# A change to a kernel

A Trainium2 kernel in raw Bass. Each change is traced through the code before it is run; then its result is given, and at the end why.

## The inputs

From the reference program:

~~~python
D_MODEL = 1024
BATCH = 1
SEQ = 512
DEPTH = 1
HEAD_DIM = 64
N_ATTN_HEADS = 8
N_KV_GROUPS = 2
HEADS_PER_GROUP = N_ATTN_HEADS // N_KV_GROUPS
ATTN_WIDTH = N_ATTN_HEADS * HEAD_DIM
CONV_WIDTH = D_MODEL - ATTN_WIDTH
KV_WIDTH = N_KV_GROUPS * HEAD_DIM
N_BRANCH = 3
CMP_BLOCK = 32
CMP_STRIDE = 16
CMP_HIDDEN = 4 * HEAD_DIM
SEL_BLOCK = 64
SEL_TOPK = 16
WINDOW = 512
Q_BLOCK = 128
CONV_K = 3
D_FF = 4 * D_MODEL
IN_WIDTH = ATTN_WIDTH + 6 * KV_WIDTH + N_BRANCH * N_ATTN_HEADS + 3 * CONV_WIDTH
EPS = 1e-6
NEG = -1e30
FORCE_BONUS = 1e4
CHUNK = 64
N_MOD = 6
M_HEADS = 4
M_QK_DIM = 128
M_V_DIM = 256
M_QK_WIDTH = M_HEADS * M_QK_DIM
M_V_WIDTH = M_HEADS * M_V_DIM
CONV_WIDTH_2 = 4
A_HEADS = 8
Q_LORA = 384
KV_LORA = 256
QK_NOPE = 128
QK_ROPE = 64
V_HEAD = 128
A_V_WIDTH = A_HEADS * V_HEAD
ROPE_THETA = 10000.0
N_BRANCHES = 2
IN_SIZES = (M_QK_WIDTH, M_QK_WIDTH, M_V_WIDTH, M_V_WIDTH, M_HEADS, M_HEADS,
            Q_LORA, KV_LORA, QK_ROPE, N_BRANCHES * D_MODEL)
def setup_inputs(seed=0):
    out = dict(first_inputs(seed))
    for name, value in second_inputs(seed + 1).items():
        if name != "x":
            out[name + "_2"] = value
    return out
def setup_inputs(seed=0):
    import zlib
    import numpy as np
    out = dict(_drawn_inputs(seed))
    spreads = {}
    factors = {'g_q': 7.37,
     'g_k': 8.0,
     'b_cmp1': 8.0,
     'b_cmp2': 7.417,
     'g_out': 3.832,
     'g_ffn_norm': 3.667,
     'mod_b_2': 4.92,
     'norm1_g_2': 8.0,
     'conv_w_2': 2.841,
     'conv_b_2': 200.0,
     'igate_b_2': 200.0,
     'fgate_b_2': 7.639,
     'q_norm_g_2': 8.0,
     'kv_norm_g_2': 8.0,
     'w_uq_2': 4.741,
     'norm2_g_2': 7.352,
     'b_group_2': 7.872,
     'b_router_2': 26.764,
     'final_norm_g_2': 21.048}
    for name, (base, spread) in spreads.items():
        noise = np.random.default_rng([zlib.crc32(name.encode()), seed]).standard_normal(out[name].shape)
        drawn = base * np.exp(spread * noise) if base else spread * noise
        out[name] = __import__('jax').numpy.asarray(drawn.astype(out[name].dtype))
    for name, factor in factors.items():
        out[name] = (out[name] * factor).astype(out[name].dtype)
    return out
~~~

## The kernel

This version passes the check below. Parts that the changes do not touch are left out, as marked.

~~~python
from contextlib import ExitStack
import concourse.bass as bass
import numpy as np
from concourse import mybir
F32 = mybir.dt.float32
F32R = mybir.dt.float32r
I32 = mybir.dt.int32
ALU = mybir.AluOpType
ACT = mybir.ActivationFunctionType
AX = mybir.AxisListType
P = 128
T = 512
D = 1024
NT = T // P
KT = D // P
PC = 256
PIECE = KT * PC
# ... lines 18 to 29 left out
def ffn_pieces():
    return [(n, r, j) for r in range(FQ) for n in ("up", "down") for j in range(4)]
# ... lines 32 to 35 left out
NE = 32
NEG_ = 4
EG = NE // NEG_
BS = 64
OVER = 16
NBLK = NE + OVER
AHEAD = 4
WE = 3 * PIECE
NSLOT = 7
WS = 4
# ... lines 46 to 62 left out
def columns(fields):
# ... lines 64 to 67 left out
    out["_"] = (0, at)
# ... lines 69 to 72 left out
TAB3 = columns([("dec", 32), ("iota", NBLK), ("thr", 8), ("tok", 2 * NT), ("iota_r", BS), ("iota_b", NBLK + 2), ("final_g", D)])
TAB3_N = TAB3["final_g"][0]
SMW = columns([("gl", KT * 24)])
SMW2 = columns([("if", KT * 8), ("gr", KT * 36)])
TAB2 = columns([("cos", NT * 32), ("sin", NT * 32), ("causal", T), ("chunk", T)])
CON = columns([("ident", P), ("tri", P), ("one", 1), ("mhalf", 1)])
BIAS = columns([("alibi", NH * T), ("cmpb", NT * NH * 32), ("cmpm", NT * 32)])
# ... lines 80 to 82 left out
def plan_groups():
# ... lines 84 to 106 left out
    for r in range(FQ):
        for j in range(4):
            g += [("up", (r * 4 + j) * 2 + f, "a") for f in range(2)]
# ... lines 110 to 112 left out
        for j in range(4):
            if j % 2:
                g += [("down", (r * 2 + j // 2) * 4 + t, "v") for t in range(NT)]
# ... lines 116 to 156 left out
    g += [("cnt", 0, "v"), ("rank", 0, "v"), ("pstart", 0, "v"), ("slots", 0, "v")]
    return g
GROUPS = plan_groups()
GIDX = {(w, i): n for n, (w, i, _) in enumerate(GROUPS)}
GRING = 3
ATTENTION_BANKS = ("qr", "down", "om", "vm", "wout")
def bank_plan():
    where, before, last, ring = [], [], {}, 0
    for n, (what, i, _) in enumerate(GROUPS):
# ... lines 166 to 171 left out
        before.append(last.get(b))
        last[b] = n
    return where, before
WHERE, BEFORE = bank_plan()
def last_groups():
    out = {}
    for p in first_pieces() + ffn_pieces() + [("mod", m) for m in range(MOD_PIECES)] + mixer_pieces():
# ... lines 179 to 194 left out
        elif k == "down":
# ... lines 196 to 212 left out
def build(nc, x, wp, par_d, con_d, smw_d, bias_d, par2_d, smw2_d, tab2_d, tab3_d, wexp, out):
    with ExitStack() as ctx:
# ... lines 215 to 217 left out
        def S(name):
            if name not in sems:
                sems[name] = ctx.enter_context(nc.semaphore(name))
            return sems[name]
        X = sb("X", NT * D)
        raw = sb("raw", 2 * PIECE)
        par = sb("par", PAR["_"][1])
        con = sb("con", CON["_"][1])
        smh, sml = sb("smh", SMW2["_"][1], F32R), sb("sml", SMW2["_"][1], F32R)
        st = sb("st", 384)
        with ExitStack() as early:
            third = early.enter_context(nc.sbuf_tensor("third", [P, 2 * PIECE], F32R))
            early.enter_context(nc.sbuf_tensor("below_keys", [P, 12416 - 2 * PIECE], F32))
# ... lines 231 to 235 left out
        with ExitStack() as dense:
            def part(name, n, dt=F32R):
                return dense.enter_context(nc.sbuf_tensor(name, [P, n], dt))
            wh, wl = part("wh", 2 * PIECE), part("wl", 2 * PIECE)
            Hh, Hl = part("Hh", KT * T), part("Hl", KT * T)
            Yh, Yl = part("Yh", KT * T), part("Yl", KT * T)
        dn_w = [sb(f"dn_w{i}", PIECE) for i in range(4)]
        gu_h, gu_l, gu_y, gu_z = (sb(n, 2 * PIECE) for n in ("gu_h", "gu_l", "gu_y", "gu_z"))
        smw = arena[:, 0:SMW["_"][1]]
        smw2 = arena[:, 0:SMW2["_"][1]]
        x_spill = nc.dram_tensor("x_spill", (P, NT * D), F32).ap()
        Xv = X[:, :].rearrange("p (t n) -> p t n", t=NT)
        def AR(a, n):
            return arena[:, a:a + n]
# ... lines 250 to 271 left out
        cw = gu_z[:, PIECE:2 * PIECE]
# ... lines 273 to 300 left out
        mraw = AR(4096, 2 * PIECE)
# ... lines 302 to 362 left out
        chunk = AR(10752, 512)
        cosT = AR(12288, 128).rearrange("p (t n) -> p t n", t=NT)
        sinT = AR(12416, 128).rearrange("p (t n) -> p t n", t=NT)
        kr2 = AR(12544, 512).rearrange("p (t u n) -> p t u n", t=NT, u=2)
        ropet = AR(13056, 256)
        kn = AR(11264, 4096).rearrange("p (h n) -> p h n", h=AH)
        SP3 = AR(15360, 1024).rearrange("p (r n) -> p r n", r=2)
        PT3 = AR(16384, 1024).rearrange("p (r n) -> p r n", r=2)
        qrr = AR(15360, 2048).rearrange("p (t n) -> p t n", t=NT)
        ya = AR(17408, 1024)
        va = Xv
        Ch, Cl = Yhv, Ylv
        tga = AR(16384, 1024).rearrange("p (r n) -> p r n", r=2)
        tba = AR(15360, 1024).rearrange("p (r n) -> p r n", r=2)
        g1row = AR(13824, 1024)
# ... lines 378 to 383 stand in the diff
        wgu = [AR(3 * PIECE, 2 * PIECE), gu_y[:, :], gu_z[:, :], AR(PIECE, 2 * PIECE), gu_h[:, :], gu_l[:, :], X[:, :]]
        wdn = [AR(5 * PIECE, PIECE), AR(0, PIECE)] + [dn_w[n][:, :] for n in (1 - last, 3 - last, last, 2 + last)] + [raw[:, PIECE:2 * PIECE]]
        xgT = AR(12288, 1024).rearrange("p (u k n) -> p u k n", u=2, k=KT)
        g2row = AR(13312, 512)
# ... lines 388 to 394 stand in the diff
            return AR(at[0] - n, n)
        def v3(n):
            return AT(NT * n).rearrange("p (t n) -> p t n", t=NT)
        Lg, gsh, gex, okey = v3(36), v3(4), v3(4), v3(4)
        oh_g, insh, key8, oh1, oh2, d2 = v3(4), v3(8), v3(8), v3(8), v3(8), v3(8)
        gmx, gsum, pg, km, m1, m2, e2 = (AT(NT) for _ in range(7))
        slots = AT(8)
        ing4 = AT(NT * 32)
        A1, A2, Sl, Tmp = v3(32), v3(32), v3(32), v3(32)
        assert at[0] >= 14848 + 1024
        w1c, w2c = AT(NT), AT(NT)
        cntc, nbc, pend = AT(1), AT(1), AT(1)
        nb8 = AT(8)
        triex = AT(32)
        ps64 = AT(32)
        own64 = AT(32)
        cmpe = AT(OVER)
        bexpf = AT(OVER)
        dst_r, dst_b = AT(8), AT(8)
        dst_ri = AT(8).bitcast(I32)
        place = AR(12288, 8 * BS).rearrange("p (c n) -> p c n", c=8)
        block_tok = AR(12288 + 8 * BS, 8 * (NBLK + 2)).rearrange("p (c n) -> p c n", c=8)
        bexp_i = AT(OVER).bitcast(I32)
        slot_i = AT(NBLK + AHEAD).bitcast(I32)
        pair_i = AT(NBLK + AHEAD).bitcast(I32)
        slot_f = AT(NBLK + AHEAD)
        second = AT(8)
# ... lines 422 to 427 stand in the diff
        tanhg, acth = (AR(14848 + n, 512)[BS:P].rearrange("p (u n) -> p u n", u=2) for n in (0, 512))
        def half_rows(v):
            return slice(BS * (v // 2), BS * (v // 2) + BS)
        def xg(v):
            return raw[half_rows(v), (v % 2) * D:(v % 2 + 1) * D]
        r12 = AR(0, 8192).rearrange("p (t k n) -> p t k n", t=NT, k=2)
        ssf, msf, rsf = AT(NT), AT(NT), AT(NT)
        ssf2 = AT(NT)
        weight_diag = AR(14848, 4 * P).rearrange("p (t k n) -> p t k n", t=2, k=2)
        G = [ctx.enter_context(nc.psum_tensor(f"G{i}", [P, 512], F32)) for i in range(GRING)]
        SA = [ctx.enter_context(nc.psum_tensor(f"SA{i}", [P, 512], F32)) for i in range(2)]
        PB = [ctx.enter_context(nc.psum_tensor(f"PB{i}", [P, 512], F32)) for i in range(2)]
        OB = ctx.enter_context(nc.psum_tensor("OB", [P, 512], F32))
        BANKS = G + SA + PB
        TABLES = dict(smw=16, bias=32, second_tables=64, causal=80, cos=96, chunk=112, tab3=128, final_g=144)
# ... lines 443 to 456 left out
        def split_pair(s):
            if s == THIRD:
                return third[:, 0:PIECE], third[:, PIECE:2 * PIECE]
            a = ((s + (s > THIRD)) % 2) * PIECE
            return wh[:, a:a + PIECE], wl[:, a:a + PIECE]
        def held_until(s):
            return None if s == THIRD else s - 3 if THIRD < s <= THIRD + 2 else s - 2
        def raw_slot(p):
            if p[0] == "mod":
                n, slot = p[1], mraw[:, (p[1] % 2) * PIECE:(p[1] % 2 + 1) * PIECE]
                return slot, S(f"mod_loaded{n % 2}"), n // 2 + 1
            n = SPL[p]
            return raw[:, (n % 2) * PIECE:(n % 2 + 1) * PIECE], S(f"raw_loaded{n % 2}"), n // 2 + 1
        def wait_raw(eng, p):
            slot, loaded, count = raw_slot(p)
            eng.wait_ge(loaded, 16 * count)
            return slot
        units = [(ty, q, h) for ty in range(2) for q in range(NT) for h in range(NH)]
        munits = [(h, q) for h in range(MH) for q in range(NT)]
        aunits = [(q, h) for q in range(NT) for h in range(AH)]
        MIXED_AT = {9: (0, 1), 12: (2, 3), 17: (4, 5)}
        M0, A0 = len(units), len(units) + len(munits)
        MSCALE = 0.25 * 128 ** -0.5
        ASCALE = 192 ** -0.5
        def bc4(a):
            return a.unsqueeze(3).to_broadcast([P, NT, NEG_, EG])
        XT = [G[0], G[1]]
        GU, AB = [G[2], SA[0]], [SA[1], PB[0]]
        YB = [PB[1], OB]
        TILE_BANKS = {1: SA, 2: [G[0], G[1]]}
        def xg_count(b):
            return 16 * (b // AHEAD) + 16
# ... lines 489 to 496 stand in the diff
        @block.sync
        def _(sp):
            def expert_gu(b):
                sp.dma_start(wgu[b % NSLOT], wexp[b, :, 0:2 * PIECE]).then_inc(S(f"gu_loaded{b % NSLOT}"), 16)
            def expert_dn(b):
                sp.dma_start(wdn[b % NSLOT], wexp[b, :, 2 * PIECE:WE]).then_inc(S(f"down_loaded{b % NSLOT}"), 16)
            def x_tile(t):
                sp.dma_start(Xv[:, t:t + 1, :], x.rearrange("(t p) n -> p t n", p=P)[:, t:t + 1, :]).then_inc(S(f"tile_loaded{t}"), 16)
            sp.dma_start(con[:, :], con_d).then_inc(S("con_loaded"), 16)
            x_tile(0)
            x_tile(1)
            sp.dma_start(par[:, :], par_d).then_inc(S("par_loaded"), 16)
            x_tile(2)
            x_tile(3)
            for n, p in enumerate(ORDER):
                if p[0] == "mod":
                    if p[1] == 0:
                        sp.wait_ge(S("ss_attn"), 1)
                        wait_group(sp, "wo", 0)
                    if p[1] >= 2:
                        sp.wait_ge(S("mod_summed"), p[1] - 1)
                elif SPL[p] >= 2:
                    sp.wait_ge(S("low_split"), SPL[p] - 1)
                if p == ("ga", 2):
                    sp.wait_ge(S("scores_ready"), A0 + len(aunits))
                    sp.wait_ge(S("score_biased"), A0 + len(aunits))
                    expert_gu(0)
                    expert_dn(0)
                slot, loaded, _ = raw_slot(p)
                sp.dma_start(slot, wp[n]).then_inc(loaded, 16)
                if n == 0:
                    sp.dma_start(smw, smw_d).then_inc(S("tables_loaded"), 16)
                if p == ("om", 0):
                    wait_freed(sp, "mod", MOD_PIECES - 1)
                    wait_group(sp, "down", 0)
                    sp.dma_start(par[:, 0:PAR2["_"][1]], par2_d).then_inc(S("tables_loaded"), 16)
                    sp.dma_start(smw2, smw2_d).then_inc(S("tables_loaded"), 16)
                if p == ("qk", 0):
                    sp.wait_ge(S("act_scaled"), 2)
                    sp.wait_ge(S("dve_scaled"), 2)
                    sp.dma_start(x_spill, X[:, :]).then_inc(S("x_spilled"), 16)
                if p == ("vm", 0):
                    sp.wait_ge(S("h2_low"), 2 * NT)
                    sp.wait_ge(S("qk_done"), 8)
                    sp.dma_start(causal, tab2_d[:, 256:768]).then_inc(S("tables_loaded"), 16)
                if p == ("qr",):
                    wait_freed(sp, "bm", 7)
                    sp.wait_ge(S("kr_normed"), 1)
                    sp.dma_start(AR(12288, 256), tab2_d[:, 0:256]).then_inc(S("tables_loaded"), 16)
# ... lines 546 to 552 left out
                if p == ("cmp", 1, 1):
                    wait_group(sp, "cmp1", 0)
                    sp.dma_start(AR(0, BIAS["_"][1]), bias_d).then_inc(S("tables_loaded"), 16)
# ... lines 556 to 574 left out
            wait_group(sp, "gr", 0)
            expert_gu(5)
            for v in range(2):
                sp.wait_ge(S(f"xg_loaded{v}"), 16)
            expert_dn(6)
            sp.wait_ge(S("x_spilled"), 32)
            expert_gu(6)
            for b in range(NE - NSLOT):
                sp.wait_ge(S("up_ready"), b + 1)
                expert_gu(b + NSLOT)
                sp.wait_ge(S("y_ready"), b + 1)
                expert_dn(b + NSLOT)
            sp.wait_ge(S("bexp_ready"), 1)
            blocks = sp.value_load(nblk_i[0:1, :], min_val=0, max_val=OVER)
            with sp.Fori(0, OVER // WS) as i:
# ... lines 590 to 609 stand in the diff
            for t in range(NT):
                sp.wait_ge(S("out_ready"), t + 1)
                parts = [slice(0, 512), slice(512, D)] if t == NT - 1 else [slice(0, D)]
                for n, part in enumerate(parts):
                    sp.wait_ge(S("out_ready"), t + n + 1)
                    sp.dma_start(out[t * P:(t + 1) * P, part], Xv[:, t, part]).then_inc(S("stored"), 16)
            sp.wait_ge(S("stored"), 16 * NT + 16)
        @block.gpsimd
        def _(pool):
            c = [0]
            def own(ins):
                c[0] += 1
                ins.then_inc(S("pool_step"), 1)
                pool.wait_ge(S("pool_step"), c[0])
            def low(p):
                s = SPL[p]
                pool.wait_ge(S("high_split"), s + 1)
                whole, (high, low_) = wait_raw(pool, p), split_pair(s)
                high = high.bitcast(F32)
                for q in range(4):
                    part = slice(q * (PIECE // 4), (q + 1) * (PIECE // 4))
# ... lines 631 to 644 left out
            for t in range(NT):
                pool.wait_ge(S("x_squared"), t + 1)
                rstd_of(rstd[:, t:t + 1], ms[:, t:t + 1], ss[:, t:t + 1], 1, D).then_inc(S("x_rstd"), 1)
            for n, p in enumerate(sp_list[:5]):
                low(p)
                if n == 2:
                    pool.wait_ge(S("smh_done"), 1)
                    pool.tensor_tensor(sml[:, 0:SMW["_"][1]], smw, smh[:, 0:SMW["_"][1]].bitcast(F32), ALU.subtract).then_inc(S("sml_done"), 1)
# ... lines 653 to 682 left out
            rstd_of(rstd, ms, ss, NT, D).then_inc(S("rstd_x"), 1)
# ... lines 684 to 687 left out
            for t in range(NT):
# ... lines 689 to 691 left out
                for q in ((0, 1), (2,), (3,), ())[t]:
                    part = slice(q * (PIECE // 4), (q + 1) * (PIECE // 4))
# ... lines 694 to 700 left out
                rstd_of(rstd2[:, t:t + 1], ms2[:, t:t + 1], ss2[:, t:t + 1], 1, D).then_inc(S("rstd_x"), 1)
# ... lines 702 to 704 left out
            for p in sp_list[NB1 + 1:NC3]:
                low(p)
            for p in sp_list[NC3:NC3 + 3]:
                low(p)
            pool.wait_ge(S("ss_c"), 1)
            own(pool.tensor_scalar(msc[:, 0:4], ssc[:, 0:4], 1.0 / CQ, EPS, ALU.mult, ALU.add))
            own(pool.tensor_scalar(msc[:, 4:8], ssc[:, 4:8], 1.0 / CKV, EPS, ALU.mult, ALU.add))
            pool.tensor_tensor(rsc, msc, mhalf.to_broadcast([P, 8]), ALU.pow).then_inc(S("heads_rstd"), 1)
            for p in sp_list[NC3 + 3:]:
                low(p)
            pool.wait_ge(S("ss_x"), 5)
            pool.wait_ge(S("ss_last"), 3)
            rstd_of(rstd2, ms2, ss2, NT, D).then_inc(S("rstd_x"), 1)
            pool.wait_ge(S("slot_idx_ready"), 1)
            pool.wait_ge(S("xn_stored"), 16)
# ... lines 720 to 729 stand in the diff
                if b < NE:
                    pool.wait_ge(S("xt_ready"), b + 1)
# ... lines 732 to 738 stand in the diff
                for v in range(WS):
                    with pool.If(WS * i + v < blocks):
                        b = NE + WS * i + v
                        pool.wait_ge(S("xt_ready"), b + 1)
                        pool.tensor_copy(idxc[0:BS, v:v + 1], slot_i[0:BS, bass.ds(b + AHEAD, 1)]).then_inc(S("idx_ready"), 1)
                        pool.tensor_copy(idxp[:, v:v + 1], pair_i[:, bass.ds(b, 1)]).then_inc(S("idx_ready"), 1)
                        pool.wait_ge(S("idx_ready"), 2 * (WS * i + v) + 2)
                        pool.sem_inc(S("gather_turn"), 1)
# ... lines 747 to 755 stand in the diff
                    own(pool.tensor_tensor(ssf[:, t:t + 1], ssf[:, t:t + 1], ssf2[:, t:t + 1], ALU.add))
                own(pool.tensor_scalar(msf[:, t:t + 1], ssf[:, t:t + 1], 1.0 / D, EPS, ALU.mult, ALU.add))
                pool.tensor_tensor(rsf[:, t:t + 1], msf[:, t:t + 1], mhalf, ALU.pow).then_inc(S("rstd_f"), 1)
        @block.scalar
        def _(act):
            c = [0]
            def own(ins):
                c[0] += 1
                ins.then_inc(S("act_step"), 1)
                act.wait_ge(S("act_step"), c[0])
            sp_list = split_pieces()
            def high(s):
                if s >= len(sp_list):
                    return
                if s >= 2 and s != THIRD:
# ... lines 771 to 786 left out
            for t in range(NT):
                act.wait_ge(S(f"tile_loaded{t}"), 16)
# ... lines 789 to 796 left out
            act.activation(smh[:, 0:SMW["_"][1]], smw, ACT.Copy).then_inc(S("smh_done"), 1)
# ... lines 798 to 893 left out
            for r in range(FQ):
                for j in range(4):
                    high(s)
                    s += 1
                    for f in range(2):
                        i = (r * 4 + j) * 2 + f
                        b = wait_group(act, "up", i)
# ... lines 901 to 903 left out
                        free_group(ins, "up", i)
                        e, n = freed_count(GIDX["up", i])
# ... lines 906 to 912 left out
            for t in range(NT - 1):
                wait_freed(act, "down", 28 + t)
# ... lines 915 to 1084 left out
            for i in range(2):
                b = wait_group(act, "g2r", i)
                r = slice(BS * i, BS * i + BS)
# ... lines 1088 to 1109 left out
            def turned_copy(b):
# ... lines 1111 to 1113 left out
                act.activation(actf[:, b % 2, :], AB[b % 2][:, 0:2 * BS], ACT.Copy).then_inc(S("act_copied"), 1)
            for b in range(NE):
# ... lines 1116 to 1120 left out
                act.activation(tanhg[:, b % 2, :], GU[b % 2][0:BS, 0:256], ACT.Tanh, scale=0.5).then_inc(S("tanh_ready"), 1)
            turned_copy(NE - 1)
            act.wait_ge(S("bexp_ready"), 1)
            blocks = act.value_load(nblk_i[0:1, :], min_val=0, max_val=OVER)
            with act.Fori(0, OVER // WS) as i:
                for v in range(WS):
                    b, u = NE + WS * i + v, v % 2
                    with act.If(WS * i + v < blocks):
                        act.wait_ge(S("up_ready"), b + 1)
                        act.wait_ge(S("tanh_free"), b - 1)
                        act.activation(tanhg[:, u, :], GU[u][0:BS, 0:256], ACT.Tanh, scale=0.5).then_inc(S("tanh_ready"), 1)
                        act.wait_ge(S("act_turned"), b + 1)
                        act.wait_ge(S("y_ready"), b - 1)
                        act.activation(actf[:, u, :], AB[u][:, 0:2 * BS], ACT.Copy).then_inc(S("act_copied"), 1)
            for t in range(NT):
                if t in TILE_BANKS:
                    act.wait_ge(S("tile_summed"), t)
                    act.activation(r12[:, t, 0, 0:512], TILE_BANKS[t][0][:, :], ACT.Square, accum_out=ssf[:, t:t + 1])
                    act.activation(r12[:, t, 0, 512:D], TILE_BANKS[t][1][:, :], ACT.Square, accum_out=ssf2[:, t:t + 1]).then_inc(S("ss_f"), 1)
                else:
                    act.wait_ge(S("x_final"), 2 if t else 1)
                    act.activation(r12[:, t, 0, :], Xv[:, t, :], ACT.Square, accum_out=ssf[:, t:t + 1]).then_inc(S("ss_f"), 1)
        @block.vector
        def _(dve):
            c = [0]
            def own(ins):
                c[0] += 1
                ins.then_inc(S("dve_step"), 1)
                dve.wait_ge(S("dve_step"), c[0])
# ... lines 1150 to 1159 left out
            def low(s):
# ... lines 1161 to 1164 left out
                for q in range(4):
                    part = slice(q * (PIECE // 4), (q + 1) * (PIECE // 4))
# ... lines 1167 to 1357 left out
            def biased(u):
# ... lines 1359 to 1363 left out
                dve.tensor_tensor_reduce(SP[:, u % 2, 0:nk], SA[u % 2][:, 0:nk], alibi[:, h, T - nk:T], -1.0, 3e38,
# ... lines 1365 to 1390 left out
            def conv_group(g):
# ... lines 1392 to 1396 left out
                if k < 4:
# ... lines 1398 to 1402 left out
                    own(dve.scalar_tensor_tensor(conv[:, f, 1:T], ctmp_u[:, 0:T - 1], cwt[:, f, 1:2], conv[:, f, 1:T], ALU.mult, ALU.add))
                    own(dve.scalar_tensor_tensor(conv[:, f, 2:T], ctmp_u[:, 0:T - 2], cwt[:, f, 0:1], conv[:, f, 2:T], ALU.mult, ALU.add))
# ... lines 1405 to 1468 left out
            for r in range(FQ):
                for j in range(4):
                    if m < MOD_PIECES:
                        mod_part(m)
                    for f in range(2):
                        i = (r * 4 + j) * 2 + f
                        wait_freed(dve, "up", i)
# ... lines 1476 to 1481 left out
                for j in range(4):
# ... lines 1483 to 1497 left out
                    for t in range(NT if j % 2 else 0):
                        i = (r * 2 + half) * 4 + t
                        xt = Xv[:, t, half * 512:(half + 1) * 512]
                        b = wait_group(dve, "down", i)
                        free_group(dve.scalar_tensor_tensor(xt, b[:, :], ms[:, t:t + 1], xt, ALU.mult, ALU.add), "down", i)
# ... lines 1503 to 1524 left out
            square_last(hraw2, ss2, "down", 31)
# ... lines 1526 to 1582 left out
            def mdecay(u):
                h, q = munits[u]
                nk = (q + 1) * P
                own(dve.tensor_tensor_reduce(Eb[:, u % 2, 0:nk], crow[:, h, 0:nk], causal[:, T - nk:T], -1.0, 3e38,
# ... lines 1587 to 1677 left out
            def abiased(u):
# ... lines 1679 to 1683 left out
                dve.tensor_tensor_reduce(SP3[:, u % 2, 0:nk], SA[u % 2][:, 0:nk], chunk[:, T - nk:T], -ASCALE, 3e38,
# ... lines 1685 to 1728 left out
            def routing_tables():
# ... lines 1730 to 1732 left out
                dve.tensor_scalar(second[:, 0:4], cols(tab3, TAB3, "tok")[:, 0:4], -8.0 * T, None, ALU.add)
                dve.tensor_scalar(second[:, 4:8], cols(tab3, TAB3, "tok")[:, 4:8], -7.0 * T, None, ALU.add)
                dve.memset(half_of[0:BS, :], 16.0 * T)
                dve.memset(half_of[BS:P, :], 16.0 * T + 1)
                dve.memset(slot_i.bitcast(F32), float(T))
# ... lines 1738 to 1798 left out
            own(dve.tensor_scalar(ps64, b[:, 0:32], float(BS), float((NE - 1) * BS), ALU.mult, ALU.add))
            dve.tensor_copy(nblkf, b[:, 33:34])
            free_group(dve.tensor_copy(pend[0:32, :], b[0:32, 32:33]), "pstart", 0)
            own(dve.tensor_tensor(own64, cols(tab3, TAB3, "iota_b")[:, 0:NE], ps64, ALU.subtract))
            own(dve.tensor_scalar(Tmp, Sl, float(BS), None, ALU.is_lt))
# ... lines 1804 to 1806 left out
            for A, k in ((A1, 0), (A2, 1)):
                own(dve.tensor_tensor(Tmp, A, Sl, ALU.mult))
                own(dve.tensor_reduce(slots[:, 4 * k:4 * k + 4].unsqueeze(2), Tmp, AX.X, ALU.add))
            own(dve.tensor_copy(dst_i[:, :], slots))
            own(dve.tensor_scalar(dst_ri[:, :], dst_i[:, :], BS - 1, None, ALU.bitwise_and))
            own(dve.tensor_copy(dst_r, dst_ri[:, :]))
            own(dve.tensor_tensor(dst_b, slots, dst_r, ALU.subtract))
            iota_b = cols(tab3, TAB3, "iota_b").unsqueeze(1).to_broadcast([P, 8, NBLK + 2])
            own(dve.tensor_tensor(block_tok, iota_b, dst_b.unsqueeze(2).to_broadcast([P, 8, NBLK + 2]), ALU.is_equal))
            own(dve.tensor_tensor(block_tok, block_tok, second.unsqueeze(2).to_broadcast([P, 8, NBLK + 2]), ALU.mult))
            dve.tensor_tensor(place, cols(tab3, TAB3, "iota_r").unsqueeze(1).to_broadcast([P, 8, BS]),
                              dst_r.unsqueeze(2).to_broadcast([P, 8, BS]), ALU.is_equal).then_inc(S("places_ready"), 1)
            b = wait_group(dve, "slots", 0)
            own(dve.tensor_scalar(slot_f[:, 0:NBLK + 2], b[:, 0:NBLK + 2], -7.0 * T, -float(T), ALU.is_ge, ALU.mult))
            dve.scalar_tensor_tensor(slot_i[:, 0:NBLK + 2], b[:, 0:NBLK + 2], 8.0 * T, slot_f[:, 0:NBLK + 2], ALU.add, ALU.add).then_inc(S("slot_idx_ready"), 1)
            free_group(dve.tensor_scalar(pair_i[:, 0:NBLK + 2], b[:, 0:NBLK + 2], 2.0, half_of, ALU.mult, ALU.add), "slots", 0)
            wait_freed(dve, "slots", 0)
            dve.tensor_scalar(cmpe[0:32, :], cols(tab3, TAB3, "iota")[0:32, 0:OVER], pend[0:32, :], None, ALU.is_ge).then_inc(S("ended_ready"), 1)
            dve.wait_ge(S("group_exp"), 1)
            own(dve.tensor_reduce(gsum.unsqueeze(2), gex, AX.X, ALU.add))
            own(dve.reciprocal(pg, gsum))
            dve.wait_ge(S("second_exp"), 1)
            own(dve.tensor_scalar(gsum, e2, 1.0, None, ALU.add))
            own(dve.reciprocal(gsum, gsum))
# ... lines 1831 to 1836 stand in the diff
            a2b = aff2.unsqueeze(2).to_broadcast([P, KT, BS])
            s2b = modv[:, 3, :].unsqueeze(2).to_broadcast([P, KT, BS])
            def scale_shift(b, u):
                dve.wait_ge(S("xt_ready"), b + 1)
                dve.tensor_tensor(xgT[:, u, :, :], XT[u][:, :].rearrange("p (k n) -> p k n", k=KT), a2b, ALU.mult).then_inc(S("xt_scaled"), 1)
                dve.wait_ge(S("xt_scaled"), b + 1)
                dve.tensor_tensor(xgT[:, u, :, :], xgT[:, u, :, :], s2b, ALU.add).then_inc(S("xgT_ready"), 1)
            def gated(b, u):
                dve.wait_ge(S("tanh_ready"), b + 1)
                dve.scalar_tensor_tensor(acth[:, u, :], tanhg[:, u, :], 1.0, GU[u][0:BS, 0:256], ALU.add, ALU.mult).then_inc(S("tanh_free"), 1)
                dve.wait_ge(S("tanh_free"), b + 1)
                dve.tensor_tensor(acth[:, u, :], acth[:, u, :], GU[u][BS:2 * BS, 0:256], ALU.mult).then_inc(S("act_whole"), 1)
            def row_out(b):
                dve.wait_ge(S("y_ready"), b + 1)
                if b >= 2:
                    dve.wait_ge(S(f"y_stored{b % 2}"), 16 * (b // 2))
                dve.tensor_tensor(yb[:, b % 2, :], YB[b % 2][:, :], g2row, ALU.mult).then_inc(S("y_copied"), 1)
            for b in range(2):
                scale_shift(b, b)
            for b in range(NE):
# ... lines 1857 to 1862 left out
            row_out(NE - 1)
            dve.wait_ge(S("bexp_ready"), 1)
            blocks = dve.value_load(nblk_i[0:1, :], min_val=0, max_val=OVER)
            with dve.Fori(0, OVER // WS) as i:
                for v in range(WS):
                    b, u = NE + WS * i + v, v % 2
                    with dve.If(WS * i + v < blocks):
# ... lines 1870 to 1873 left out
                        dve.wait_ge(S(f"y_stored{u}"), 16 * (NE // 2) + 32 * i + 16 * (v // 2))
                        dve.tensor_tensor(yb[:, u, :], YB[u][:, :], g2row, ALU.mult).then_inc(S("y_copied"), 1)
# ... lines 1876 to 1879 left out
            dve.wait_ge(S("tables_loaded"), TABLES["final_g"])
            dve.wait_ge(S("x_back"), 32)
            def final(t):
                dve.wait_ge(S("rstd_f"), t + 1)
                if t in TILE_BANKS:
                    for half in range(2):
                        part = slice(half * 512, (half + 1) * 512)
                        ins = dve.scalar_tensor_tensor(Xv[:, t, part], TILE_BANKS[t][half][:, :], rsf[:, t:t + 1], final_g[:, part], ALU.mult, ALU.mult)
                elif t == NT - 1:
                    for half in range(2):
                        part = slice(half * 512, (half + 1) * 512)
                        ins = dve.scalar_tensor_tensor(Xv[:, t, part], Xv[:, t, part], rsf[:, t:t + 1], final_g[:, part], ALU.mult, ALU.mult)
                        if half == 0:
                            ins.then_inc(S("out_ready"), 1)
                else:
# ... lines 1895 to 1903 stand in the diff
            summed_here(3)
            final(1)
            final(2)
            final(3)
        @block.tensor
        def _(pe):
            done = [0]
            def group(what, i):
                n = GIDX[what, i]
                assert n == done[0], (what, i, n, done[0])
                done[0] += 1
                return opened(what, i)
            def opened(what, i):
                n = GIDX[what, i]
                if BEFORE[n] is not None:
# ... lines 1919 to 1932 left out
            def wide_rows(what, p, i0, part, act=None, ready=None, whole=False, before=None):
                h, l = act or (Hhv, Hlv)
                a, b = (w.rearrange("p (k n) -> p k n", n=512) for w in weights(p))
                for t in range(NT):
                    if before is not None:
                        before(t)
# ... lines 1939 to 1954 left out
            def rows(what, p, act=None, kts=range(KT), names=None, tps=range(2), first=False):
# ... lines 1956 to 1987 left out
            def narrow_turned(what, src, n):
                wait_freed(pe, what, 0)
                bank = group(what + "T", 0)
# ... lines 1991 to 1993 left out
            rows("kcvc", ("kcvc",), first=True)
            for tp in range(2):
                rows("ksvs", ("ksvs",), tps=(tp,))
# ... lines 1997 to 1999 left out
            rows("kwvw", ("kwvw",))
            for j in range(2):
                rows(("q", j), ("q", j))
# ... lines 2003 to 2147 left out
            wide_rows("wo", ("wo", 1), 4, 1, act=(Yhv, Ylv), whole=True, before=attention_turned)
# ... lines 2149 to 2161 left out
            for r in range(FQ):
                for j in range(4):
                    a, b = (w.rearrange("p (k n) -> p k n", n=PC) for w in weights(("up", r, j)))
                    for f in range(2):
                        bank = group("up", (r * 4 + j) * 2 + f)
# ... lines 2167 to 2175 left out
                for j in range(4):
                    wide_rows("down", ("down", r, j), (r * 2 + j // 2) * 4, j % 2, act=(Yhv, Ylv), ready=8 * r if j < 2 else None)
# ... lines 2178 to 2189 left out
            wide_rows("om", ("om", 0), 0, 0, before=between)
            wide_rows("om", ("om", 1), 0, 1, before=lambda t: pe.wait_ge(S("h2_low"), NT + t + 1))
# ... lines 2192 to 2422 left out
            def hold(n):
                for _ in range(n):
# ... lines 2425 to 2444 left out
            bank = group("slots", 0)
            for c in range(8):
                for u in range(2):
                    ins = pe.matmul(bank[BS * u:BS * u + BS, 0:NBLK + 2], place[:, c, :], block_tok[:, c, :], start=c == 0, stop=c == 7)
# ... lines 2449 to 2451 left out
            wait_freed(pe, "slots", 0)
            def gate_up(b, u, s):
                wg = wgu[s].rearrange("p (j k n) -> p j k n", j=2, k=KT)
                for k in range(KT):
                    for j in range(2):
                        ins = pe.matmul(GU[u][BS * j:BS * j + BS, 0:256], xgT[:, u, k, :], wg[:, j, k, :], start=k == 0, stop=k == KT - 1)
                ins.then_inc(S("up_ready"), 1)
            def down(b, u, s):
                wd = wdn[s].rearrange("p (k n) -> p k n", k=2)
                for k in range(2):
                    for half in range(2):
                        ins = pe.matmul(YB[u][BS * half:BS * half + BS, :], actf[:, u, k * BS:(k + 1) * BS], wd[:, k, half * 512:(half + 1) * 512],
                                        start=k == 0, stop=k == 1)
                ins.then_inc(S("y_ready"), 1)
            def rows_turned(u, v, first):
                for k in range(KT):
                    args = XT[u][:, k * BS:(k + 1) * BS], xg(v)[:, k * P:(k + 1) * P], ident[half_rows(v), half_rows(v)]
                    ins = first(*args) if k == 0 else pe.transpose(*args)
                ins.then_inc(S("xt_ready"), 1)
            def act_turned(u, first):
                for f in range(2):
                    args = AB[u][:, f * BS:(f + 1) * BS], acth[:, u, f * P:(f + 1) * P], ident[BS:P, BS:P]
                    ins = first(*args) if f == 0 else pe.transpose(*args)
                ins.then_inc(S("act_turned"), 1)
            def turn_and_down(b):
# ... lines 2477 to 2482 left out
                if b + 3 < NE + 2:
                    rows_of(b + 3)
                pe.wait_ge(S(f"down_loaded{b % NSLOT}"), slot_count(b))
# ... lines 2486 to 2488 left out
                down(b, b % 2, b % NSLOT)
# ... lines 2490 to 2499 left out
            hold(3)
            for b in range(NE):
                pe.wait_ge(S("xgT_ready"), b + 1)
                pe.wait_ge(S(f"gu_loaded{b % NSLOT}"), slot_count(b))
                if b >= 2:
                    pe.wait_ge(S("act_whole"), b - 1)
                gate_up(b, b % 2, b % NSLOT)
                if b == 0:
                    rows_of(2)
                else:
                    turn_and_down(b - 1)
            turn_and_down(NE - 1)
            pe.wait_ge(S("bexp_ready"), 1)
            blocks = pe.value_load(nblk_i[0:1, :], min_val=0, max_val=OVER)
            with pe.Fori(0, OVER // WS) as i:
# ... lines 2515 to 2521 stand in the diff
                        gate_up(b, u, s)
                        pe.wait_ge(S(f"xg_loaded{(v + 2) % WS}"), xg_count(NE) + 16 * i + 16 * ((v + 2) // WS))
                        rows_turned(u, (v + 2) % WS, turned_by_matmul)
# ... lines 2525 to 2544 stand in the diff
def _kxn(w):
    k, n = w.shape
    return w.reshape(k // P, P, n).transpose(1, 0, 2).reshape(P, -1)
def _col(v):
    return v.reshape(-1, P).T
def _rows(v):
    return np.broadcast_to(v.reshape(1, -1), (P, v.size))
def _padded(a):
    return np.concatenate([a, np.zeros((P, PIECE - a.shape[1]), a.dtype)], 1)
def _piece(inp, p):
    k, c = p[0], PC
    w, w2 = inp["w_in"][0], inp["w_in_2"][0]
    first = {"kcvc": 512, "ksvs": 768, "kwvw": 1024}
    conv = {"hc": 1304, "cg": 1816, "bg": 2328}
    second = {"qk": 0, "gm": 3784, "ga": 4808}
    square = {"mod": "mod_w_2", "bm": "w_branch_m_2", "ba": "w_branch_a_2"}
    if k in ("wo", "down", "om", "vm", "wout"):
        m = {"wo": inp["w_o"][0], "down": inp["w_down"][0][p[1] * D:(p[1] + 1) * D], "om": w2[:, 2048:3072], "vm": w2[:, 1024:2048],
# ... lines 2563 to 2569 left out
    if k == "cmp":
        return _kxn(inp["w_cmp1"][0, p[1]][p[2] * D:(p[2] + 1) * D])
# ... lines 2572 to 2574 left out
    if k == "up":
# ... lines 2576 to 2579 left out
    if k in second:
        o = second[k] + p[1] * c
        return _kxn(w2[:, o:o + c])
    if k == "c3":
        latent = np.concatenate([w2[:, 3080:3784], np.zeros((D, 64), w2.dtype)], 1)
# ... lines 2585 to 2606 left out
def _constants():
    p, j = np.arange(P)[:, None], np.arange(T)[None]
    con = [np.eye(P), np.triu(np.ones((P, P))), np.ones((P, 1)), np.full((P, 1), -0.5)]
    slope = np.power(np.float32(2.0), np.float32(-8.0) * np.arange(1, NH + 1, dtype=np.float32) / NH).astype(np.float32)
    dist = (p + (T - P) - j).astype(np.float32)
    alibi = np.where(dist[:, None] >= 0, -slope[None, :, None] * dist[:, None], NEG)
    tok = np.arange(T).reshape(NT, P).T
# ... lines 2614 to 2617 left out
    ang = np.arange(T, dtype=np.float32)[:, None] * inv[None]
    tab2 = [f(ang).reshape(NT, P, 32).transpose(1, 0, 2).reshape(P, -1) for f in (np.cos, np.sin)]
    j = j - (T - P)
# ... lines 2621 to 2623 left out
_OUTS = [((1, T, D), "float32")]
def kernel(**inputs):
# ... lines 2626 to 2631 left out
    tab3 = np.concatenate([_rows(np.arange(32, 0, -1)), _rows(np.arange(NBLK)), _rows(BS * np.arange(8) + 1),
                           np.arange(T).reshape(NT, P).T, np.arange(T).reshape(NT, P).T, _rows(np.arange(BS)),
                           _rows(BS * np.arange(NBLK + 2)), _rows(inputs["final_norm_g_2"])], 1, dtype=np.float32)
    experts = [inputs[n][0].reshape(NE, -1, P, inputs[n].shape[-1]).transpose(0, 2, 1, 3).reshape(NE, P, PIECE)
               for n in ("w_expert_gate_2", "w_expert_up_2", "w_expert_down_2")]
    laid = {
# ... lines 2638 to 2641 left out
        "tab2": tab2, "tab3": tab3, "wexp": np.concatenate(experts, 2),
# ... lines 2643 to 2645 left out
    for name, a in laid.items():
        a = np.ascontiguousarray(a)
        arrays[f"in_{name}_dram"] = a
        args.append(nc.dram_tensor(f"in_{name}_dram", a.shape, mybir.dt.from_np(a.dtype), kind="ExternalInput").ap())
    out = nc.dram_tensor("out_0_dram", (T, D), F32, kind="ExternalOutput").ap()
# ... lines 2651 to 2653 left out
~~~

## The check

Each version is built for the chip and then run in the instruction-level simulator with its race detector on. The run must end, and the outputs must be finite and agree with the reference within bounds. A version can fail by a data race, a semaphore race, a deadlock, NaN or inf, wrong values, a read of memory that it has not written, or a refusal by the build. The simulator fills memory that was never written with NaN and refuses most reads of bytes that still belong to an earlier tile. The race detector takes semaphore waits and drains, with what follows from them, as order. Queue order serves between TensorE's matmuls and transposes, except in the row-tile case below; on another engine it does not order a compute instruction's write after an earlier compute instruction's read, whatever the distance. It also counts as data races, when nothing orders them, two engines on one PSUM bank and 32-partition quadrant, reads included; two matmuls from different row tiles of one tiling mode into one bank and quadrant; and two Pool instructions in which different Q7 cores both read or both write the same 16 partitions, the cores being counted from each operand's start partition. A wait on an engine's compute instruction covers its earlier compute instructions. Most reads of SBUF or PSUM bytes last written under another tensor's name are refused, padding included.

## Change 1, to the kernel above

~~~diff
--- before.py
+++ after.py
@@ -378,6 +378,7 @@
         wtmp = AR(12288, 1024).rearrange("p (r n) -> p r n", r=2)
         xn_rows = nc.dram_tensor("xn_rows", (T, D), F32).ap()
         y_rows = nc.dram_tensor("y_rows", (2 * T * 2, D // 2), F32).ap()
+        y_over = nc.dram_tensor("y_over", (2 * T * 2, D // 2), F32).ap()
         xn = raw[:, :].rearrange("p (t n) -> p t n", t=NT)
         tri_r, one_r, Aa = route[:, 0:P], route[:, P:P + 2], route[:, P + 2:2 * P + 2].rearrange("p (t n) -> p t n", t=NT)
         last = len(split_pieces()) % 2
@@ -388,7 +389,7 @@
         yb = AR(13824, D).rearrange("p (u n) -> p u n", u=2)
         tab3 = AR(14848, TAB3_N)
         at = [14848 + TAB3_N]
-        final_g = gu_h[:, 0:D]
+        final_g = AR(8192, D)
         def AT(n):
             at[0] += n
             assert at[0] <= 18560
@@ -422,6 +423,8 @@
         half_of = AT(1)
         dst_i = AT(8).bitcast(I32)
         idxc, idxp = AT(WS).bitcast(I32), AT(WS).bitcast(I32)
+        over_f = AT(8)
+        over_i = AT(8).bitcast(I32)
         nblkf = AT(1)
         nblk_i = AT(1).bitcast(I32)
         actf = AT(2 * P).rearrange("p (u n) -> p u n", u=2)
@@ -489,8 +492,8 @@
         def slot_count(b):
             return 16 * (b // NSLOT) + 16
         def over_slot(v):
-            s = (NE - WS + v) % NSLOT
-            return s, 16 * len(range(s, NE, NSLOT))
+            up, down_ = (4, 5, 2, 1)[v], (4, 5, 2, 6)[v]
+            return up, 16 * len(range(up, NE, NSLOT)), down_, 16 * len(range(down_, NE, NSLOT))
         def SPsq(f):
             return AR(10368 + 512 * (f if f < 3 else 1), 512)
         block = ctx.enter_context(nc.Block())
@@ -590,20 +593,19 @@
                 for v in range(WS):
                     with sp.If(WS * i + v < blocks):
                         e = sp.value_load(bexp_i[0:1, bass.ds(WS * i + v, 1)], min_val=0, max_val=NE - 1)
-                        s, _ = over_slot(v)
+                        s, _, sd, _ = over_slot(v)
                         sp.wait_ge(S("up_ready"), NE - WS + WS * i + v + 1)
                         sp.dma_start(wgu[s].rearrange("p (o n) -> p o n", o=1),
                                      wexp[bass.ds(e, 1), :, 0:2 * PIECE].rearrange("o p n -> p o n")).then_inc(S(f"gu_loaded{s}"), 16)
                         sp.wait_ge(S("y_ready"), NE - WS + WS * i + v + 1)
-                        sp.dma_start(wdn[s].rearrange("p (o n) -> p o n", o=1),
-                                     wexp[bass.ds(e, 1), :, 2 * PIECE:WE].rearrange("o p n -> p o n")).then_inc(S(f"down_loaded{s}"), 16)
+                        sp.dma_start(wdn[sd].rearrange("p (o n) -> p o n", o=1),
+                                     wexp[bass.ds(e, 1), :, 2 * PIECE:WE].rearrange("o p n -> p o n")).then_inc(S(f"down_loaded{sd}"), 16)
             sp.wait_ge(S("up_ready"), 28)
             sp.dma_start(X[:, :], x_spill).then_inc(S("x_back"), 16)
             sp.wait_ge(S("y_ready"), NE)
             sp.dma_start(final_g, tab3_d[:, TAB3_N:TAB3_N + D]).then_inc(S("tables_loaded"), 16)
             for u in range(2):
                 sp.wait_ge(S(f"y_stored{u}"), 16 * (NE // 2))
-            sp.wait_ge(S("over_stored"), blocks + 1)
             for t in range(NT):
                 for k in range(2):
                     sp.dma_start(r12[:, t, k, :], y_rows.rearrange("(k t p h) n -> t k p (h n)", k=2, t=NT, p=P)[t, k]).then_inc(S((f"first_picked{t}", f"tile_loaded{t}")[k]), 16)
@@ -720,10 +722,9 @@
             def gather(v, index):
                 pool.indirect_dma_start(xg(v), None, xn_rows, bass.IndirectOffsetOnAxis(ap=index, axis=0),
                                         bounds_check=T - 1, oob_is_err=False).then_inc(S(f"xg_loaded{v}"), 16)
-            def scatter(u, index):
-                pool.indirect_dma_start(y_rows, bass.IndirectOffsetOnAxis(ap=index, axis=0), yb[:, u, :], None,
+            def scatter(u, index, rows):
+                pool.indirect_dma_start(rows, bass.IndirectOffsetOnAxis(ap=index, axis=0), yb[:, u, :], None,
                                         bounds_check=4 * T - 1, oob_is_err=False).then_inc(S(f"y_stored{u}"), 16)
-            pool.sem_inc(S("over_stored"), 1)
             for b in range(AHEAD):
                 gather(b, slot_i[0:BS, b:b + 1])
             for b in range(NE + 3):
@@ -732,7 +733,7 @@
                     gather(b % AHEAD, slot_i[0:BS, b + AHEAD:b + AHEAD + 1])
                 if b >= 3:
                     pool.wait_ge(S("y_copied"), b - 2)
-                    scatter((b - 3) % 2, pair_i[:, b - 3:b - 2])
+                    scatter((b - 3) % 2, pair_i[:, b - 3:b - 2], y_rows)
             pool.wait_ge(S("bexp_ready"), 1)
             blocks = pool.value_load(nblk_i[0:1, :], min_val=0, max_val=OVER)
             with pool.Fori(0, OVER // WS) as i:
@@ -747,9 +748,15 @@
                         gather(v, idxc[0:BS, v:v + 1])
                         pool.wait_ge(S("y_copied"), b + 1)
                         pool.sem_inc(S("gather_turn"), 1)
-                        scatter(v % 2, idxp[:, v:v + 1])
+                        scatter(v % 2, idxp[:, v:v + 1], y_over)
                         pool.wait_ge(S(f"y_stored{v % 2}"), 16 * (NE // 2) + 32 * i + 16 * (v // 2) + 16)
-                        pool.sem_inc(S("over_stored"), 1)
+            for t in range(NT):
+                for k in range(2):
+                    loaded, count = ((f"first_picked{t}", 16), (f"tile_loaded{t}", 32))[k]
+                    pool.wait_ge(S(loaded), count)
+                    pool.indirect_dma_start(r12[:, t, k, :], None, y_over.rearrange("(r h) n -> r (h n)", h=2),
+                                            bass.IndirectOffsetOnAxis(ap=over_i[:, 4 * k + t:4 * k + t + 1], axis=0),
+                                            bounds_check=2 * T - 1, oob_is_err=False).then_inc(S(loaded), 16)
             for t in range(NT):
                 pool.wait_ge(S("ss_f"), t + 1)
                 if t in TILE_BANKS:
@@ -1831,6 +1838,8 @@
             own(dve.tensor_tensor(w1c, pg, gsum, ALU.mult))
             own(dve.tensor_tensor(w2c, w1c, e2, ALU.mult))
             own(dve.tensor_copy(nblk_i, nblkf))
+            own(dve.tensor_scalar(over_f, slots, float(NE * BS), 8.0 * T, ALU.is_lt, ALU.mult))
+            own(dve.scalar_tensor_tensor(over_i, second, 8.0 * T, over_f, ALU.add, ALU.add))
             dve.wait_ge(S("ended_summed"), 1)
             own(dve.tensor_scalar(bexpf, OB[:, 0:OVER], float(NE - 1), None, ALU.min))
             dve.tensor_copy(bexp_i[:, :], bexpf).then_inc(S("bexp_ready"), 1)
@@ -1895,9 +1904,9 @@
                     ins = dve.scalar_tensor_tensor(Xv[:, t, :], Xv[:, t, :], rsf[:, t:t + 1], final_g, ALU.mult, ALU.mult)
                 ins.then_inc(S("out_ready"), 1)
             def summed_here(t):
-                dve.wait_ge(S(f"first_picked{t}"), 16)
+                dve.wait_ge(S(f"first_picked{t}"), 32)
                 own(dve.scalar_tensor_tensor(Xv[:, t, :], r12[:, t, 0, :], w1c[:, t:t + 1], Xv[:, t, :], ALU.mult, ALU.add))
-                dve.wait_ge(S(f"tile_loaded{t}"), 32)
+                dve.wait_ge(S(f"tile_loaded{t}"), 48)
                 dve.scalar_tensor_tensor(Xv[:, t, :], r12[:, t, 1, :], w2c[:, t:t + 1], Xv[:, t, :], ALU.mult, ALU.add).then_inc(S("x_final"), 1)
             summed_here(0)
             final(0)
@@ -2515,7 +2524,7 @@
                 for v in range(WS):
                     b, u = NE + WS * i + v, v % 2
                     with pe.If(WS * i + v < blocks):
-                        s, before = over_slot(v)
+                        s, before, sd, before_down = over_slot(v)
                         pe.wait_ge(S("xgT_ready"), b + 1)
                         pe.wait_ge(S(f"gu_loaded{s}"), before + 16 * i + 16)
                         pe.wait_ge(S("act_whole"), b - 1)
@@ -2525,20 +2534,20 @@
                         pe.wait_ge(S("act_whole"), b + 1)
                         pe.wait_ge(S("act_copied"), b - 1)
                         act_turned(u, turned_by_matmul)
-                        pe.wait_ge(S(f"down_loaded{s}"), before + 16 * i + 16)
+                        pe.wait_ge(S(f"down_loaded{sd}"), before_down + 16 * i + 16)
                         pe.wait_ge(S("act_copied"), b + 1)
                         pe.wait_ge(S("y_copied"), b - 1)
-                        down(b, u, s)
+                        down(b, u, sd)
             pe.wait_ge(S("x_back"), 32)
             pe.wait_ge(S("diagonals_ready"), 1)
             for t, banks in TILE_BANKS.items():
                 for half in range(2):
                     pe.matmul(banks[half][:, :], ident, Xv[:, t, half * 512:(half + 1) * 512], start=True, stop=False)
             for n, (t, banks) in enumerate(TILE_BANKS.items()):
-                pe.wait_ge(S(f"first_picked{t}"), 16)
+                pe.wait_ge(S(f"first_picked{t}"), 32)
                 for half in range(2):
                     pe.matmul(banks[half][:, :], weight_diag[:, n, 0, :], r12[:, t, 0, half * 512:(half + 1) * 512], start=False, stop=False)
-                pe.wait_ge(S(f"tile_loaded{t}"), 32)
+                pe.wait_ge(S(f"tile_loaded{t}"), 48)
                 for half in range(2):
                     ins = pe.matmul(banks[half][:, :], weight_diag[:, n, 1, :], r12[:, t, 1, half * 512:(half + 1) * 512], start=False, stop=True)
                 ins.then_inc(S("tile_summed"), 1)
~~~

### Trace

1. The hunks in order.
- New DRAM tensor `y_over`, same shape as `y_rows`.
- `final_g` moves from `gu_h[:, 0:D]` to `AR(8192, D)`.
- New `over_f`, `over_i`, 8 columns each from `AT`; later `AT` offsets move by 16.
- `over_slot` returns up slots (4,5,2,1), down slots (4,5,2,6) and their counts.
- SP overflow loop: down weights go to `wdn[sd]`, `down_loaded{sd}`.
- SP: `wait_ge(over_stored, blocks + 1)` is removed before the `r12` loads.
- Pool: `scatter` takes its target; `over_stored` increments go; overflow blocks scatter into `y_over`.
- Pool: eight new indirect gathers `y_over` to `r12[:, t, k, :]`, on `first_picked{t}` and `tile_loaded{t}`.
- DVE: writes `over_f`, `over_i`; `summed_here` waits rise to 32 and 48.
- PE: slot counts follow `over_slot`; final waits rise to 32 and 48.

2. Old slots. (28+v) % 7 gave 0,1,2,3, the slots of blocks 28..31. The wait `up_ready >= NE - WS + WS*i + v + 1` is 29+v at i=0, meaning block 28+v is done with its weights.

3. New slots, last ordinary user. Slot 4: blocks 4,11,18,25. Slot 5: up to 26. Slot 2: up to 30. Slot 1: up to 29. Slot 6: up to 27. For v=0 the wait 29 covers block 25; v=1, 30 covers 26; v=2, 31 covers block 30 exactly; v=3, 32 covers 29 and, on `y_ready`, 27. At i=1, v=0 the wait is 33, which is overflow block 32, the earlier user of the slot. At i=3, v=3 it is 44, block 43, the same v at i=2. The reuse holds on every trip.

4. Counts. `range(4,32,7)` has 4 members, 64; slot 5, 64; slot 2 has 2,9,16,23,30, 80; slot 1, 80; slot 6, 64. Each equals the static loads on that semaphore, and PE waits before+16i+16 with one load per trip per slot. Each semaphore carries one DMA in flight.

5. Why those slots? `r12 = AR(0, 8192)` with PIECE = 2048. `wgu[0]` is 6144..10240, `wgu[3]` is 2048..6144, `wdn[1]` is 0..2048: all overlap `r12`. `wdn[0]` is 10240..12288. The new up slots are `gu_h`, `gu_l`, `gu_z`, `gu_y`; the down slots are three `dn_w` and, for slot 6, `raw[:, PIECE:2*PIECE]`. `xg` uses `raw` columns 0..2048 only, so `wdn[6]` is clear of it. No overflow load touches `r12`.

6. `final_g` at arena 8192..9216 is the down-free upper half of `wgu[0]`, last read by `gate_up` of block 28. The load waits `y_ready >= NE`, a PE increment later than that matmul, which covers it. It starts where `r12` ends. The move was needed because `gu_h`, slot 4, is now an overflow slot. DVE still waits `tables_loaded >= 144`, and writes and reads both go under `arena`.

7. The removed `over_stored` wait. Do the `r12` loads still follow the writes of `y_rows`? `y_rows` is now written only by the 32 ordinary scatters, 16 per parity, 256 per semaphore. SP waits `y_stored{u} >= 256`. Can an overflow scatter help fill 256? Overflow scatter u needs `y_copied >= b+1`, whose DVE write waits `y_stored{u} >= 256 + 32i + 16(v//2)`. So it is issued only after the full 256, and the wait has one way to be met. The arena bytes under `r12` were last read by blocks 28, 29, 31, covered by `y_ready >= 32`. ACT's writes into `r12[:, t, 0]` come after `x_final` or `tile_summed`, as before.

8. What the plain `r12` loads now read. `y_rows` has 2048 half-rows, one pair per (token, choice). Before the change every pair was scattered there, by an ordinary or an overflow block. Now a pair whose slot is at or above NE·BS = 2048 goes to `y_over`, so its two half-rows of `y_rows` are never written, yet `y_rows.rearrange(...)[t, k]` loads all of them. This arises when some expert takes more than 64 of the 1024 choices. The mean is 32, but `b_router_2` is scaled by 26.8 and `b_group_2` by 7.9, which skews routing, so `blocks > 0` is likely. The DMA then copies NaN fill into those `r12` rows. It is a copy of a DRAM tensor with no other name on the bytes; whether such a copy is refused or carries the fill, the Trainium skill does not say. The stated behaviour is a NaN fill, with refusal for bytes under another name. If the fill is carried, no compute reads the rows before the gather replaces them.

9. The index. `second` is tok − 8T for k=0 and tok − 7T for k=1. Adding 8T gives tok and tok+512, the row of `(r h) n -> r (h n)`, which has 1024 rows of 1024. `over_f` is 4096 where slot < 2048, pushing the index above `bounds_check` 1023, so that row is skipped; otherwise 0. Column 4k+t matches `slots[:, 4k:4k+4]`. On the scatter side the slot table holds `second`, and `pair_i` = 2·second + 16T + half = 2(tok + kT) + half, the same row. All values are below 2^24, exact into I32; an fp32 op with I32 output has the form of the `slot_i` write, all operands SBUF from partition 0.

10. Order of the index. Both DVE ops go through `own`; `slots` and `second` were written earlier and followed by `own` waits. `bexp_ready` is incremented by a later DVE instruction, and Pool waits on it before its loop, so `over_i` is written before any gather.

11. The gathers. `y_over` writes: after each overflow scatter Pool waits for its full `y_stored` count, so all are landed before the loop exits. Write after write on `r12[:, t, k]`: Pool waits `first_picked{t} >= 16` or `tile_loaded{t} >= 32`, the SP load's completion (`tile_loaded` held 16 from the first x tile). The gather, issued after that wait, raises them to 32 and 48; DVE and PE wait on exactly those. Only in-bounds rows, which were scattered, are read from `y_over`. With `blocks = 0` every index is skipped; the Trainium skill, "DMA: Bandwidth & Descriptors", states that all 16 engines post the increment on the software path whatever the shape.

12. Cycles. SP's `r12` loads follow its own loop and wait only on ordinary-block counts; SP's loop needs PE progress, which needs Pool's loop, which needs nothing from SP's tail. Pool's gathers precede its `ss_f` waits, and `ss_f` needs the gathers. `AT` grows 16 columns against the assert 18560, and the growth is small.

13. Weighing. Slot reuse, counts and the new orders close on printed waits. The riskiest access is the SP load of `y_rows` rows that no scatter writes (step 8); their NaN is replaced by the gather that `dve.wait_ge(first_picked, 32)` and `tile_loaded, 48` wait for, before any arithmetic. A refusal of that load as unwritten memory is the main way to fail; the `AT` assert is a lesser one. The forecast is a pass.

Verdict before the run: it passes the check (chance of passing: 66 in 100).

### Result

The version produced NaN or inf.

~~~text
NonfiniteError: y_rows has 4096 nan elements, 3.125%
~~~

## Trying a fix

Step 8 found it: the 128 by 1024 load of `y_rows` has 131072 elements, and 4096, or 3.125%, are four pairs scattered only to `y_over`. The source needs finite bytes before its scatters; `y_over`, named whole by the gathers, gets the same filling.

~~~diff
--- before.py
+++ after.py
@@ -539,4 +539,7 @@
                     sp.wait_ge(S("dve_scaled"), 2)
                     sp.dma_start(x_spill, X[:, :]).then_inc(S("x_spilled"), 16)
+                    for rows in (y_rows, y_over):
+                        for k in range(2):
+                            sp.dma_start(rows.rearrange("(k r h) n -> k r (h n)", k=2, h=2)[k], x).then_inc(S("y_filled"), 16)
                 if p == ("vm", 0):
                     sp.wait_ge(S("h2_low"), 2 * NT)
@@ -728,4 +731,5 @@
             for b in range(AHEAD):
                 gather(b, slot_i[0:BS, b:b + 1])
+            pool.wait_ge(S("y_filled"), 64)
             for b in range(NE + 3):
                 if b < NE:
~~~

Four copies of finite `x` cover both tensors. Pool waits for all 64 increments before any scatter, and SP reaches the loads through `y_stored`, so writes and reads are ordered. Overflow rows of `r12` are still replaced by the gathers. `y_filled` takes the place of the removed `over_stored`. The risks are the DRAM-to-DRAM form of the copy and a fault in the gathers, which the failed run may not have reached. Chance of passing: 77 in 100.

The patched version stopped with an error in the simulator.

~~~text
RuntimeError: Attempt to update semaphore #152 first_picked0 in software dma but it must start at 0 and instead its value is 16
~~~

### A second try, on top of the first

The run shows the first fault gone: `y_rows` no longer appears in the message, and a second fault that it hid now shows. SP loads `r12[:, 0, 0, :]` with `S("first_picked0")`, raising it from 0 to 16. Pool waits for that 16 and issues its first gather on the same semaphore. That gather is a software DMA, whose semaphore must stand at 0 at its first use; the message reports 16. The added gather loop sets this off for every tile, and on `tile_loaded{t}`, at 32 by then. Software and hardware DMAs need separate semaphores. Counting both plain loads of a tile on `tile_loaded{t}`, from 16 to 48, frees `first_picked{t}` for both gathers, from 0 to 32. This adds no semaphore and fits the printed consumer waits.

~~~diff
--- before.py
+++ after.py
@@ -612,5 +612,5 @@
             for t in range(NT):
                 for k in range(2):
-                    sp.dma_start(r12[:, t, k, :], y_rows.rearrange("(k t p h) n -> t k p (h n)", k=2, t=NT, p=P)[t, k]).then_inc(S((f"first_picked{t}", f"tile_loaded{t}")[k]), 16)
+                    sp.dma_start(r12[:, t, k, :], y_rows.rearrange("(k t p h) n -> t k p (h n)", k=2, t=NT, p=P)[t, k]).then_inc(S(f"tile_loaded{t}"), 16)
             for t in range(NT):
                 sp.wait_ge(S("out_ready"), t + 1)
@@ -757,9 +757,8 @@
             for t in range(NT):
                 for k in range(2):
-                    loaded, count = ((f"first_picked{t}", 16), (f"tile_loaded{t}", 32))[k]
-                    pool.wait_ge(S(loaded), count)
+                    pool.wait_ge(S(f"tile_loaded{t}"), 48)
                     pool.indirect_dma_start(r12[:, t, k, :], None, y_over.rearrange("(r h) n -> r (h n)", h=2),
                                             bass.IndirectOffsetOnAxis(ap=over_i[:, 4 * k + t:4 * k + t + 1], axis=0),
-                                            bounds_check=2 * T - 1, oob_is_err=False).then_inc(S(loaded), 16)
+                                            bounds_check=2 * T - 1, oob_is_err=False).then_inc(S(f"first_picked{t}"), 16)
             for t in range(NT):
                 pool.wait_ge(S("ss_f"), t + 1)
~~~

Each gather now starts on a semaphore that only software DMAs raise. Pool issues it after both loads of the tile, and DVE and PE wait for 32 on `first_picked{t}` before reading, which is the full total of the two gathers; 48 is likewise the full total of `tile_loaded{t}`. No wait sits between two increments in flight. What remains open is the gather itself, its index conversion and skipped rows, which have not yet been compared with the reference. Chance of passing: 84 in 100.

The patched version passed the check.

The patched version passed; it was not run on a chip. Separate semaphores cure the second fault; the message itself asks only for 0 where the software DMA first uses the semaphore, so the second try's "Software and hardware DMAs need separate semaphores" says more than the run shows. The fill from `x` only quiets the check on `y_rows`, since by the code the gathers replace those rows of `r12` before any engine reads them, with or without the fill. The fill of `y_over` was not tested alone. Given up: the gather for k=0 now waits for both loads of its tile, and its reader waits for both gathers, so those overlaps are gone.

## Why change 1 failed

The deciding rule comes from the first run: the simulator stops on NaN in the `y_rows` data that a DMA reads, without regard to a later overwrite. Before the change every scatter targeted `y_rows`, and `sp.wait_ge(S("over_stored"), blocks + 1)` held the same load back. The filler is never used in arithmetic and changes no result. By the code, the `y_over` gather replaces those rows of `r12` before DVE or PE reads them, so only the checker objects there (not run on a chip).

The second rule comes from the first try's run: a semaphore must stand at 0 when a software DMA first uses it. The Trainium skill, "DMA: Bandwidth & Descriptors", gives the same rule: a dedicated semaphore, at 0 at the first DMA use. Before the change no printed software DMA raised `first_picked{t}` or `tile_loaded{t}`.

The trace in hindsight. Step 8 found the load, and step 13 ranked it the riskiest access, then dismissed it. Step 8 said "If the fill is carried, no compute reads the rows before the gather replaces them". It assumed that NaN counts only when it reaches arithmetic, and it weighed only a refusal as unwritten memory. The check lists "NaN or inf" as a failure without limiting it to arithmetic. The printed code showed a full-slice read of rows with no writer whenever `blocks > 0`, which step 8 itself called likely. That was enough to forecast a failure.

Step 11 missed the second fault. It noted that the loads had already raised both semaphores and looked only at the order of the counts, not at the rule that a software DMA must find its semaphore at 0 at its first use. It cited the skill's page on DMA for the increments of the software path, and the rule on the first use stands on that page too.

Step 11's "Only in-bounds rows, which were scattered, are read from `y_over`" rests on a further assumption, that the simulator looks only at the rows which the in-bounds indices name. The patched version fills `y_over` as well; whether the gather fails without that fill is not run. One small slip: step 6's 8192..9216 is only half of the upper half of `wgu[0]`. The `AT` assert did not fire.

To carry over. When a change splits a data-dependent scatter across two DRAM tensors, check whether a plain DMA still reads the whole of one of them. Rows that no scatter writes hold NaN in the simulator, and here they stopped the run even though a later gather would have overwritten their copy. When a DMA is added on an existing semaphore, check also whether anything else raised it before: a software DMA needs one that stands at 0 at its first use.
